# A change to a kernel

A Trainium2 kernel in raw Bass. Each change is traced through the code before it is run; then its result is given, and at the end why.

## The inputs

From the reference program:

~~~python
D_MODEL = 2048
BATCH = 1
SEQ = 256
DEPTH = 2
DIFF_HEADS = 6
DIFF_HD = 64
DIFF_VD = 2 * DIFF_HD
GLA_HEADS = 4
GLA_DK = 64
GLA_DV = 128
GLA_GATE_RANK = 16
GLA_TAU = 16.0
GLA_CHUNK = 64
MLA_HEADS = 6
MLA_Q_RANK = 512
MLA_KV_RANK = 256
MLA_NOPE = 128
MLA_ROPE = 64
MLA_VD = 128
ROPE_THETA = 10000.0
D_FF = 5632
Q_BLOCK = 128
EPS = 1e-6
IN_SPLIT_SIZES = (
    DIFF_HEADS * 2 * DIFF_HD,
    DIFF_HEADS * 2 * DIFF_HD,
    DIFF_HEADS * DIFF_VD,
    GLA_HEADS * GLA_DK,
    GLA_HEADS * GLA_DK,
    GLA_HEADS * GLA_DV,
    GLA_GATE_RANK,
    GLA_HEADS * GLA_DV,
    MLA_Q_RANK,
    MLA_KV_RANK,
    MLA_ROPE,
)
IN_COLS = sum(IN_SPLIT_SIZES)
MIX_WIDTH = DIFF_HEADS * DIFF_VD + GLA_HEADS * GLA_DV + MLA_HEADS * MLA_VD
kernel_name = "hybrid_diffattn_gla_mla_parallel_heads"
_drawn_inputs = setup_inputs
def setup_inputs(seed: int = 0) -> dict:
    key = jax.random.key(seed)
    ks = jax.random.split(key, 24)
    f32 = jnp.float32
    def w(k, shape, fan_in):
        return jax.random.normal(k, shape, f32) * (fan_in ** -0.5)
    def gain(k, shape):
        return 1.0 + 0.02 * jax.random.normal(k, shape, f32)
    return {
        "x": jax.random.normal(ks[0], (BATCH, SEQ, D_MODEL), f32),
        "positions": jnp.broadcast_to(jnp.arange(SEQ, dtype=jnp.int32), (BATCH, SEQ)),
        "attn_norm": gain(ks[1], (DEPTH, D_MODEL)),
        "w_in": w(ks[2], (DEPTH, D_MODEL, IN_COLS), D_MODEL),
        "diff_lambda_q1": 0.1 * jax.random.normal(ks[3], (DEPTH, DIFF_HD), f32),
        "diff_lambda_k1": 0.1 * jax.random.normal(ks[4], (DEPTH, DIFF_HD), f32),
        "diff_lambda_q2": 0.1 * jax.random.normal(ks[5], (DEPTH, DIFF_HD), f32),
        "diff_lambda_k2": 0.1 * jax.random.normal(ks[6], (DEPTH, DIFF_HD), f32),
        "diff_subln": gain(ks[7], (DEPTH, DIFF_VD)),
        "gla_gate_w": w(ks[8], (DEPTH, GLA_GATE_RANK, GLA_HEADS * GLA_DK), GLA_GATE_RANK),
        "gla_gate_b": 0.01 * jax.random.normal(ks[9], (DEPTH, GLA_HEADS * GLA_DK), f32),
        "gla_norm": gain(ks[10], (DEPTH, GLA_DV)),
        "mla_q_norm": gain(ks[11], (DEPTH, MLA_Q_RANK)),
        "mla_w_q_b": w(ks[12], (DEPTH, MLA_Q_RANK, MLA_HEADS * (MLA_NOPE + MLA_ROPE)), MLA_Q_RANK),
        "mla_kv_norm": gain(ks[13], (DEPTH, MLA_KV_RANK)),
        "mla_w_kv_b": w(ks[14], (DEPTH, MLA_KV_RANK, MLA_HEADS * (MLA_NOPE + MLA_VD)), MLA_KV_RANK),
        "w_out": w(ks[15], (DEPTH, MIX_WIDTH, D_MODEL), MIX_WIDTH),
        "ffn_norm": gain(ks[16], (DEPTH, D_MODEL)),
        "w_gate": w(ks[17], (DEPTH, D_MODEL, D_FF), D_MODEL),
        "w_up": w(ks[18], (DEPTH, D_MODEL, D_FF), D_MODEL),
        "w_down": w(ks[19], (DEPTH, D_FF, D_MODEL), D_FF),
        "final_norm": gain(ks[20], (D_MODEL,)),
    }
def setup_inputs(seed=0):
    import zlib
    import numpy as np
    out = dict(_drawn_inputs(seed))
    spreads = {}
    factors = {'diff_subln': 4.107,
     'gla_gate_b': 8.0,
     'gla_norm': 6.468,
     'mla_q_norm': 8.0,
     'mla_kv_norm': 8.0,
     'ffn_norm': 2.921,
     'final_norm': 2.873}
    for name, (base, spread) in spreads.items():
        noise = np.random.default_rng([zlib.crc32(name.encode()), seed]).standard_normal(out[name].shape)
        drawn = base * np.exp(spread * noise) if base else spread * noise
        out[name] = __import__('jax').numpy.asarray(drawn.astype(out[name].dtype))
    for name, factor in factors.items():
        out[name] = (out[name] * factor).astype(out[name].dtype)
    return out
~~~

## The kernel

This version passes the check below. Parts that the changes do not touch are left out, as marked.

~~~python
from contextlib import ExitStack
import numpy as np
import concourse.bass as bass
from concourse import mybir
F32 = mybir.dt.float32
F32R = mybir.dt.float32r
U8 = mybir.dt.uint8
I32 = mybir.dt.int32
ALU = mybir.AluOpType
ACT = mybir.ActivationFunctionType
AX = mybir.AxisListType
P = 128
D_MODEL, SEQ, DEPTH = 2048, 256, 2
DIFF_HEADS, DIFF_HD, DIFF_VD = 6, 64, 128
GLA_HEADS, GLA_DK, GLA_DV, GLA_RANK, GLA_TAU = 4, 64, 128, 16, 16.0
MLA_HEADS, MLA_Q_RANK, MLA_KV_RANK, MLA_NOPE, MLA_ROPE, MLA_VD = 6, 512, 256, 128, 64, 128
ROPE_THETA, D_FF, EPS = 10000.0, 5632, 1e-6
NT = SEQ // P
KT = D_MODEL // P
FT = D_FF // P
NCH = 512
FF_CHUNKS = D_FF // NCH
LEAD = 3
# ... lines 24 to 32 left out
IN_COLS = C_KR + MLA_ROPE
# ... lines 34 to 40 stand in the diff
U_FF = U_OUT + 4 * (D_MODEL // NCH)
U_DOWN = U_FF + 8 * FF_CHUNKS
DOWN_KT = [range(4 * u, 4 * u + 4) for u in range(8)] + [range(32 + 3 * u, 35 + 3 * u) for u in range(4)]
UNITS = U_DOWN + len(DOWN_KT) * (D_MODEL // NCH)
QUADS = UNITS // 4
# ... lines 46 to 51 left out
OUT_KT = [[6, 7, 8, 9], [10, 11, 12, 13], [14, 15, 0, 1], [2, 3, 4, 5]]
# ... lines 53 to 59 stand in the diff
    def put(n, *steps):
        at.setdefault(n, []).extend(steps)
# ... lines 62 to 71 left out
    put(23, ("gla_silu", 0))
    for h in range(MLA_HEADS):
        put(U_MLA + 2 * h, ("mla_q", h))
# ... lines 75 to 80 stand in the diff
        put(U_LATE + 4 * c + 3, ("evac", len(EARLY) + c))
# ... lines 82 to 107 stand in the diff
            "level_mm": lambda _: [6, 7], "rope_turn": lambda _: [4, 5],
            "head_scores": lambda j: [6] if j < MLA_HEADS else [6, 7], "head_turn": lambda _: [4],
            "head_out": lambda _: [5], "gla_out": lambda _: [6, 7], "diff_turn": lambda _: [4, 5],
# ... lines 111 to 124 left out
        for step in HOOKS[n]:
# ... lines 126 to 144 left out
A_GQT = A_QR + NT * 8 * MLA_ROPE
A_GKT = A_GQT + 2 * SEQ
A_B = A_GKT + 2 * SEQ
A_QL = A_B + 2 * SEQ
A_KL = A_QL + 2 * 2 * SEQ
A_ATT = A_KL + 2 * 2 * SEQ
A_CROSS = A_ATT + 2 * NT * 2 * P
# ... lines 152 to 156 left out
K_ID, K_INV, K_LAM, K_END = 0, P, P + MLA_ROPE // 2, P + MLA_ROPE // 2 + 2 * DEPTH
# ... lines 158 to 164 stand in the diff
            final_norm, consts, levels, causal, out):
    with ExitStack() as ctx:
        def sem(name):
            return ctx.enter_context(nc.semaphore(name))
# ... lines 169 to 180 left out
        p2 = arena("p2", [P, NT, P2], F32, A_P2)
# ... lines 182 to 190 left out
        gqt = arena("gqt", [P, 2, SEQ], F32, A_GQT)
        gkt = arena("gkt", [P, 2, SEQ], F32, A_GKT)
# ... lines 193 to 195 left out
        ql = arena("ql", [P, 2, 2, SEQ], F32, A_QL)
        kl = arena("kl", [P, 2, 2, SEQ], F32, A_KL)
# ... lines 198 to 203 left out
        lam_prod = arena("lam_prod", [P, 2 * DIFF_HD], F32, A_CROSS)
# ... lines 205 to 213 left out
        row_sb = place("row_sb", [P, W_END], F32, g_at)
# ... lines 215 to 218 left out
        held = place("held", [P, 2 * MLA_HEADS], F32, small_at + 64)
        lam2 = place("lam2", [P, 2], F32, small_at + 128)
# ... lines 221 to 243 left out
        esum = sb("esum", [P, 8], F32)
# ... lines 245 to 248 left out
        lo_made = [sem(f"lo_made{s}") for s in range(4)]
        used = [sem(f"used{s}") for s in range(4)]
        acc_out_act = [sem(f"acc_out_act{p}") for p in range(2)]
        acc_out_vec = [sem(f"acc_out_vec{p}") for p in range(2)]
        bank_full = {b: sem(f"bank_full{b}") for b in USES}
        bank_free = {b: sem(f"bank_free{b}") for b in USES}
        setup_in, rows_in, halves_made = sem("setup_in"), sem("rows_in"), sem("halves_made")
        consts_in = sem("consts_in")
        x_in = [sem(f"x_in{c}") for c in range(4)]
        squared = sem("squared")
        x_added = sem("x_added")
        ms_made, rstd_made = sem("ms_made"), sem("rstd_made")
        xn_act = sem("xn_act")
        xt_hi_made = sem("xt_hi_made")
        m_squared, qa_scaled = sem("m_squared"), sem("qa_scaled")
        qa_hi_made = sem("qa_hi_made")
        roped, rope_mul = sem("roped"), sem("rope_mul")
        kr_in = sem("kr_in")
        gate_neg, gate_ln, gate_silu = sem("gate_neg"), sem("gate_ln"), sem("gate_silu")
# ... lines 268 to 273 stand in the diff
        act_chain, vec_chain = sem("act_chain"), sem("vec_chain")
# ... lines 275 to 280 stand in the diff
            return pd[:, t, col:col + n] if col < C_GQ else p2c(t, col, n)
        def unit_shape(n):
            n %= UNITS
# ... lines 284 to 294 left out
        def _(sp):
            sp.dma_start(k_sb[:, :], consts).then_inc(consts_in, 16)
            for c in range(4):
                part = slice(c * NCH, (c + 1) * NCH)
                sp.dma_start(resid[:, :, part], x[:, part].rearrange("(t p) d -> p t d", p=P)).then_inc(x_in[c], 16)
# ... lines 300 to 318 left out
            with sp.Fori(0, DEPTH) as layer:
# ... lines 320 to 342 left out
                with sp.Fori(0, FF_CHUNKS) as f:
                    for i in range(8):
                        w = w_gate if i < 4 else w_up
                        load(quad(U_FF + i) + 2 * f, U_FF + i,
                             halves_of(w, layer, range(4 * (i % 4), 4 * (i % 4) + 4), f * NCH, NCH))
                for c in range(4):
# ... lines 349 to 355 stand in the diff
            for t in range(NT):
# ... lines 357 to 360 left out
        def _(pe):
            pe.wait_ge(consts_in, 16)
            with pe.Fori(0, DEPTH) as layer:
                def need(s, per_layer, k):
                    pe.wait_ge(s, layer * per_layer + k)
# ... lines 366 to 370 left out
                def projected_by_now(chunks):
                    parity, r = chunk_round(chunks - 1)
                    need(acc_out_act[parity], R_OUT, r + 1)
                    need(acc_out_vec[parity], R_OUT, r + 1)
# ... lines 375 to 406 left out
                def norm_turn(which, rounds):
                    for r in rounds:
                        need(x_added, 16, (0 if which == "norm1" else 8) + NT * (r // 2 + 1))
                        b = 4 + r % 4
                        ps = bank_taken((which, r), b)
                        for i in range(2):
                            for t in range(NT):
                                kt = 2 * r + i
                                mm = transpose(ps[:, i * SEQ + t * P:i * SEQ + (t + 1) * P], resid[:, t, kt * P:(kt + 1) * P])
                        mm.then_inc(bank_full[b], 1)
# ... lines 417 to 471 left out
                def level_mm(i):
# ... lines 473 to 478 left out
                    for par in range(2):
                        ps = bank_taken(("level_mm", i), 6 + par)
                        rows_ = slice(par * 64, par * 64 + 64)
                        for g in range(2):
# ... lines 483 to 486 left out
                            for t in range(NT):
                                at = (t * 2 + g) * P
# ... lines 489 to 501 left out
                def rope_turn(_):
                    need(roped, 1, 1)
                    for b in range(2):
# ... lines 505 to 509 left out
                                               qr[:, t, 2 * pair:2 * pair + 2, :].rearrange("p a b -> p (a b)"))
# ... lines 511 to 517 stand in the diff
                            for t in range(NT):
                                col = part * DIFF_QK + (3 * g + h) * P
                                mm = transpose(ps[:, k * SEQ + t * P:k * SEQ + (t + 1) * P], pd[:, t, col:col + P])
                        mm.then_inc(bank_full[b], 1)
                def head_scores(j):
                    key = ("head_scores", j)
                    if j < MLA_HEADS:
                        if j == 0:
                            copied(("rope_turn", 0), 4)
                            copied(("rope_turn", 0), 5)
                            for parity in range(2):
                                need(acc_out_act[parity], R_OUT, R_LATE)
                        ps = bank_taken(key, 6)
                        r = slice(64 * (j % 2), 64 * (j % 2) + 64)
                        for t in range(NT):
                            dst = ps[:, t * P:t * P + (t + 1) * P]
                            n = (t + 1) * P
                            pe.matmul(dst, qnt[:, j, t * P:n], knt[:, j, 0:n], start=True, stop=False)
                            mm = pe.matmul(dst, qrt[r, j // 2, t * P:n], qrt[r, 3, 0:n], start=False, stop=True)
                        mm.then_inc(bank_full[6], 1)
                        return
                    h = j - MLA_HEADS
                    copied(("diff_turn", 2 * (h // 3) + 1), 4)
                    copied(("diff_turn", 2 * (h // 3) + 1), 5)
                    for branch in range(2):
                        ps = bank_taken(key, 6 + branch)
                        r = slice(64 * branch, 64 * branch + 64)
                        for t in range(NT):
                            n = (t + 1) * P
                            mm = pe.matmul(ps[:, t * P:t * P + n], dqt[r, h % 3, t * P:n], dkt[r, h % 3, 0:n],
                                           start=True, stop=True)
                        mm.then_inc(bank_full[6 + branch], 1)
                def head_turn(j):
# ... lines 551 to 558 left out
                def head_out(j):
                    copied(("head_turn", j), 4)
# ... lines 561 to 567 stand in the diff
                        return pd[:, t, C_DV + (j - MLA_HEADS) * P:C_DV + (j - MLA_HEADS + 1) * P]
                    ps, p = bank_taken(("head_out", j), 5), pt[PT_OF[j]]
# ... lines 570 to 572 left out
                def mix_turn(kt0):
# ... lines 574 to 589 left out
                steps = {"qa_turn": qa_turn, "gla_turn": gla_turn, "gla_logits": gla_logits, "level_mm": level_mm,
                         "gla_out": gla_out, "rope_turn": rope_turn, "diff_turn": diff_turn, "head_scores": head_scores,
                         "head_turn": head_turn, "head_out": head_out, "mix_turn": mix_turn}
                def hook(n):
# ... lines 594 to 600 stand in the diff
                        if c == 0:
                            for r in (2 * u, 2 * u + 1):
# ... lines 603 to 610 stand in the diff
                        mla_unit(h, kv)
                        hook(U_MLA + 2 * h + kv)
                for c in range(len(LATE)):
# ... lines 614 to 618 left out
                for pair in range(2):
                    acc_taken(0, R_OUT + pair)
                    acc_taken(1, R_OUT + pair)
                    for i in range(8):
                        if pair == 0 and i % 2 == 0:
                            for kt0 in {kt - kt % 2 for kt in OUT_KT[i // 2]}:
                                copied(("mix_turn", kt0), 4 + kt0 // 2 % 2)
# ... lines 626 to 632 stand in the diff
                        pe.wait_ge(bank_free[b], layer * USES[b] + ROUND[("ff_turn", 0)][b] + f + 1)
# ... lines 634 to 639 left out
                def ff_chunk(f, first):
                    for half in range(2):
                        acc_taken(half, R_FF, not first, f)
                        for u in range(4):
                            if first and half == 0:
                                for r in (2 * u, 2 * u + 1):
# ... lines 646 to 653 stand in the diff
                with pe.Fori(1, FF_CHUNKS) as f:
# ... lines 655 to 665 left out
        def _(act):
            count = [0]
            def link(ins):
                count[0] += 1
                ins.then_inc(act_chain, 1)
                return count[0]
# ... lines 672 to 678 left out
            def round_unit(quad, n):
                s = n % 4
# ... lines 681 to 687 stand in the diff
                def need(s, per_layer, k):
                    act.wait_ge(s, layer * per_layer + k)
                def bank_in(key, b):
# ... lines 691 to 701 left out
                                       accum_out=ssq[:, t, c:c + 1]).then_inc(squared, 1)
# ... lines 703 to 708 stand in the diff
                                           scale=gain(g0 + 2 * r + i)).then_inc(xt_hi_made, 1)
                    squares_of(3, 8 * seen)
# ... lines 711 to 721 left out
                def qa_rms(_):
                    need(acc_out_vec[1], R_OUT, 1)
                    need(acc_out_act[1], R_OUT, 1)
                    for t in range(NT):
                        for i, (col, n) in enumerate(((C_QA, MLA_Q_RANK), (C_KVA, MLA_KV_RANK))):
                            at, m = 4 * i + t * n // SEQ, n // SEQ
                            act.activation(qnt[:, at:at + m, :].rearrange("p a b -> p (a b)"), p2c(t, col, n), ACT.Square,
                                           accum_out=m_ss[:, 2 * i + t:2 * i + t + 1]).then_inc(m_squared, 1)
                def qa_turn(b):
                    ps = bank_in(("qa_turn", b), 4 + b)
                    for i in range(2):
                        act.activation(qa_hi[:, 2 * b + i, :], ps[:, i * SEQ:(i + 1) * SEQ], ACT.Copy,
                                       scale=gain(G_QA + 2 * b + i)).then_inc(qa_hi_made, 1)
# ... lines 735 to 740 left out
                def gla_turn(_):
# ... lines 742 to 744 left out
                    act.activation(gqt[:, :, :].rearrange("p a b -> p (a b)"), ps[:, :], ACT.Copy,
                                   scale=GLA_DK ** -0.5).then_inc(bank_free[4], 1)
                def gla_decay(_):
# ... lines 748 to 751 left out
                def gla_silu(_):
                    need(acc_out_vec[1], R_OUT, 3)
# ... lines 754 to 762 stand in the diff
                       .then_inc(bank_free[4], 1)
                def diff_turn(i):
                    dst = dkt if i % 2 else dqt
# ... lines 766 to 772 stand in the diff
                        act.activation(lam2e[:, :], lam2[:, :], ACT.Exp).then_inc(lam_exp, 1)
                    need(masked, HEADS, j + 1)
                    for branch in range(1 if j < MLA_HEADS else 2):
                        for t in range(NT):
                            k = 4 * (j % 2) + 2 * branch + t
                            part = e_of(j)[branch][:, t * P:t * P + (t + 1) * P]
                            last = act.activation(part, part, ACT.Exp, bias=nmx[:, k:k + 1], scale=scale,
                                                  accum_out=esum[:, k:k + 1])
                    last.then_inc(exped, 1)
                def head_turn(j):
                    ps = bank_in(("head_turn", j), 4)
                    act.activation(pt[PT_OF[j]][:, :], ps[:, 0:3 * P], ACT.Copy).then_inc(bank_free[4], 1)
                def mix_turn(kt0):
                    ps = bank_in(("mix_turn", kt0), 4 + kt0 // 2 % 2)
# ... lines 787 to 798 stand in the diff
                    if n >= U_OUT and (n - U_OUT) % 8 >= 6 and n < U_FF - 1:
# ... lines 800 to 806 left out
                def ff_chunk(f, first):
                    for i in range(8):
# ... lines 809 to 811 left out
                        if i == 3:
                            if first:
                                need(rstd_made, len(POW), POW["norm2"] + 1)
                            act.wait_ge(used[3], layer * QUADS + (U_FF + 3) // 4 + 2 + 2 * f)
                            for t in range(NT):
                                act.activation(act_sb[:, t, :], bank[t][:, :], ACT.Silu, scale=rstd_x[:, t:t + 1]).then_inc(silu_made, 1)
                ff_chunk(0, True)
                with act.Fori(1, FF_CHUNKS) as f:
# ... lines 820 to 826 stand in the diff
                        squares_of(i // len(DOWN_KT), 16)
# ... lines 828 to 833 left out
            act.activation(xn[:, 1, :], resid[:, 1, :], ACT.Copy, scale=rstd_x[:, 1:2]).then_inc(xn_act, 1)
            assert count[0] == ACT_LINKS, count[0]
        @block.gpsimd
        def _(pool):
            pool.memset(halves[:, :], -0.5).then_inc(halves_made, 1)
            pool.wait_ge(halves_made, 1)
            with pool.Fori(0, DEPTH) as layer:
                def need(s, per_layer, k):
                    pool.wait_ge(s, layer * per_layer + k)
# ... lines 843 to 846 left out
                for n in range(U_FF):
                    for name, arg in HOOKS.get(n, []):
                        if name == "qa_rms":
                            power("mla", 4)
                        if name == "gla_rms":
# ... lines 852 to 866 stand in the diff
                            need(waves, 1, 1)
# ... lines 868 to 873 left out
                            pool.tensor_tensor(turn4[:, :, :, :], b, cos, ALU.mult).then_inc(rope_mul, 1)
# ... lines 875 to 878 left out
        def _(vec):
            count = [0]
            def rest_of_unit(quad, n):
                s = n % 4
                kts, cols = unit_shape(n)
                vec.wait_ge(hi_made[s], quad + 1)
                vec.tensor_tensor(w_lo[s][:, 0:kts * cols], stage[s][:, 0:kts * cols],
                                  w_hi[s][:, 0:kts * cols].bitcast(F32), ALU.subtract).then_inc(lo_made[s], 1)
            for i, free in enumerate([*used, *bank_free.values()]):
                vec.memset(mx[:, i:i + 1], 0.0).then_inc(free, 1)
            for c in range(4):
                vec.wait_ge(x_in[c], 16)
                vec.memset(esum[:, c:c + 1], 1.0).then_inc(x_added, NT)
            vec.wait_ge(consts_in, 16)
            vec.wait_ge(setup_in, 64)
# ... lines 894 to 900 stand in the diff
                    vec.wait_ge(s, layer * per_layer + k)
                def link(ins):
                    count[0] += 1
                    ins.then_inc(vec_chain, 1)
                    need(vec_chain, VEC_LINKS, count[0])
# ... lines 906 to 919 left out
                def scaled(n, width, of):
                    vec.tensor_scalar(ms[:, 0:n], of, 1.0 / width, EPS, ALU.mult, ALU.add).then_inc(ms_made, 1)
# ... lines 922 to 927 stand in the diff
                            kt = 2 * r + i
                            ins = vec.scalar_tensor_tensor(xt_lo[:, kt, :], ps[:, i * SEQ:(i + 1) * SEQ], gain(g0 + kt),
                                                           xt_hi[:, kt, :].bitcast(F32), ALU.mult, ALU.subtract)
                        ins.then_inc(bank_free[4 + r % 4], 1)
                    vec.wait_ge(squared, layer * 16 + 8 * seen + 8)
# ... lines 933 to 967 left out
                def qa_turn(b):
                    ps = bank_in(("qa_turn", b), 4 + b)
                    need(qa_hi_made, 6, 2 * b + 2)
                    for i in range(2):
                        k = 2 * b + i
                        ins = vec.scalar_tensor_tensor(qa_lo[:, k, :], ps[:, i * SEQ:(i + 1) * SEQ], gain(G_QA + k),
# ... lines 974 to 983 left out
                def gla_turn(_):
                    ps = bank_in(("gla_turn", 0), 5)
                    vec.tensor_copy(gkt[:, :, :].rearrange("p a b -> p (a b)"), ps[:, :]).then_inc(bank_free[5], 1)
# ... lines 987 to 995 left out
                def gla_decay(_):
# ... lines 997 to 1001 left out
                    link(ins)
                    link(vec.memset(att[:, :, :, :, :].rearrange("p a b c d -> p (a b c d)"), 0.0))
# ... lines 1004 to 1016 stand in the diff
                        ps = masked_bank_in(("level_mm", i), 6 + par)
# ... lines 1018 to 1031 left out
                def gla_rms(_):
# ... lines 1033 to 1036 left out
                def gla_gated(_):
# ... lines 1038 to 1040 left out
                    for t in range(NT):
# ... lines 1042 to 1046 left out
                        ins = vec.tensor_tensor(p2c(t, C_GV, NCH), p2c(t, C_GV, NCH), p2c(t, C_GO, NCH), ALU.mult)
                    ins.then_inc(gla_mixed, 1)
                def rope(_):
                    need(acc_out_vec[0], R_OUT, R_LATE)
                    vec.tensor_copy(qr[:, :, 6, :], p2[:, :, C_KR - C_GQ:C_KR - C_GQ + 64]).then_inc(kr_in, 1)
# ... lines 1052 to 1055 left out
                def rope_turn(_):
# ... lines 1057 to 1070 stand in the diff
                    mla = j < MLA_HEADS
                    for branch in range(1 if mla else 2):
                        ps = masked_bank_in(("head_scores", j), 6 + branch)
                        for t in range(NT):
                            k, n = 4 * (j % 2) + 2 * branch + t, (t + 1) * P
                            ins = vec.tensor_tensor_reduce(e_of(j)[branch][:, t * P:t * P + n], ps[:, t * P:t * P + n],
                                                           caus_sb[:, 2 * P - n:2 * P], 1.0, NEG * 4, ALU.add, ALU.max,
                                                           mx[:, k:k + 1])
                        ins.then_inc(bank_free[6 + branch], 1)
                    for b in (6,) if mla else (6, 7):
                        copied(("head_scores", j), b)
# ... lines 1082 to 1090 stand in the diff
                        link(vec.tensor_tensor(lam[:, :], lam2e[:, 0:1], lam2e[:, 1:2], ALU.subtract))
                        l0 = k_sb[:, bass.ds(K_LAM + 2 * layer, 1)]
                        link(vec.tensor_tensor(lam[:, :], lam[:, :], l0, ALU.add))
                    link(vec.reciprocal(rsum[:, :], esum[:, k]))
                    link(vec.tensor_scalar(rsum[:, 2:4], rsum[:, 2:4], lam[:, 0:1], None, ALU.mult))
                    for t in range(NT):
                        b = e_of(j)[1][:, t * P:t * P + (t + 1) * P]
                        ins = vec.tensor_scalar(b, b, rsum[:, 2 + t:3 + t], None, ALU.mult)
                    link(ins)
                    for t in range(NT):
                        a, b = (x[:, t * P:t * P + (t + 1) * P] for x in e_of(j))
                        ins = vec.scalar_tensor_tensor(a, a, rsum[:, t:t + 1], b, ALU.mult, ALU.subtract)
                    ins.then_inc(probs_made, 1)
# ... lines 1104 to 1109 stand in the diff
                        ins.then_inc(bank_free[5], 1)
# ... lines 1111 to 1114 left out
                def diff_rms(g):
# ... lines 1116 to 1123 left out
                def diff_scale(g):
                    need(rstd_made, len(POW), POW[f"diff{g}"] + 1)
                    for t in range(NT):
# ... lines 1127 to 1130 left out
                        ins = vec.tensor_tensor(o, o, w, ALU.mult)
                    ins.then_inc(diff_mixed, 1)
                def mix_turn(kt0):
                    b = 4 + kt0 // 2 % 2
                    ps = bank_in(("mix_turn", kt0), b)
                    order = [6, 8, 10, 12, 14, 0, 2, 4].index(kt0)
# ... lines 1137 to 1140 left out
                steps = {"evac": evac, "angles": angles_made, "qa_rms": qa_rms, "qa_scale": qa_scale, "qa_turn": qa_turn, "mla_q": mla_q,
# ... lines 1142 to 1148 stand in the diff
                    for t in range(NT):
                        part = resid[:, t, c * NCH:(c + 1) * NCH]
                        vec.tensor_tensor(part, bank[2 * parity + t][:, :], part, ALU.add)\
# ... lines 1152 to 1158 stand in the diff
                    if n >= U_OUT and (n - U_OUT) % 8 >= 6:
# ... lines 1160 to 1162 left out
                def ff_turn(f):
                    for b in (4, 5):
                        vec.wait_ge(bank_full[b], layer * USES[b] + ROUND[("ff_turn", 0)][b] + f + 1)
                        vec.wait_ge(ft_hi_made, layer * (2 * FF_CHUNKS) + 2 * f + b - 3)
                        at = bass.ds(f * 4 + 2 * (b - 4), 2)
# ... lines 1168 to 1170 left out
                def ff_chunk(f, first):
                    for i in range(8):
# ... lines 1173 to 1175 left out
                        if i == 7:
                            if first:
                                need(rstd_made, len(POW), POW["norm2"] + 1)
                            vec.wait_ge(used[3], layer * QUADS + (U_FF + 7) // 4 + 2 + 2 * f)
# ... lines 1180 to 1185 left out
                with vec.Fori(1, FF_CHUNKS) as f:
# ... lines 1187 to 1193 stand in the diff
                        c = i // len(DOWN_KT)
# ... lines 1195 to 1197 left out
            vec.tensor_reduce(ms[:, 0:NT], ssq[:, :, :], AX.X, ALU.add).then_inc(vec_chain, 1)
            vec.wait_ge(vec_chain, DEPTH * VEC_LINKS + 1)
            vec.tensor_scalar(ms[:, 0:NT], ms[:, 0:NT], 1.0 / D_MODEL, EPS, ALU.mult, ALU.add).then_inc(ms_made, 1)
# ... lines 1201 to 1205 left out
            vec.tensor_tensor(xn[:, 1, :], xn[:, 1, :], last_gain[:, :], ALU.mult).then_inc(out_made, 1)
# ... lines 1207 to 1220 left out
    for layer in range(DEPTH):
        first = 0.8 - 0.6 * np.exp(-0.3 * layer)
        consts[:, K_LAM + 2 * layer:K_LAM + 2 * layer + 2] = first, 1.0 - first
    key, query = np.arange(P)[:, None], np.arange(P)[None, :]
    levels = np.zeros((P, len(LEVELS), P), np.float32)
    for i, size in enumerate(LEVELS):
# ... lines 1227 to 1249 left out
~~~

## The check

Each version is built for the chip and then run in the instruction-level simulator with its race detector on. The run must end, and the outputs must be finite and agree with the reference within bounds. A version can fail by a data race, a semaphore race, a deadlock, NaN or inf, wrong values, a read of memory that it has not written, or a refusal by the build. The simulator fills memory that was never written with NaN and refuses most reads of bytes that still belong to an earlier tile.

## Change 1, to the kernel above

~~~diff
--- before.py
+++ after.py
@@ -34,7 +34,7 @@
 DIFF_QK = DIFF_HEADS * 2 * DIFF_HD
 G3 = 3 * 2 * DIFF_HD
 EARLY = [(C_QA, MLA_Q_RANK), (C_KVA, IN_COLS - C_KVA), (C_GQ, NCH), (C_GV, NCH), (C_GR, 272), (C_GR + 272, 256)]
-LATE = [(part + g * G3, G3) for g in range(2) for part in (0, DIFF_QK, 2 * DIFF_QK)]
+LATE = [(part + g * G3, G3) for g in range(2) for part in (0, DIFF_QK)] + [(2 * DIFF_QK + g * G3, G3) for g in range(2)]
 U_MLA = 4 * len(EARLY)
 U_LATE = U_MLA + 2 * MLA_HEADS
 U_OUT = U_LATE + 4 * len(LATE)
@@ -53,7 +53,9 @@
 LEVELS = [64, 32, 16, 8, 4, 2, 1, 0]
 N_LEVELS = 1 + len(LEVELS)
 HEADS = MLA_HEADS + DIFF_HEADS
-SCORES_AT = [41, 42, 43, 44, 45, 46, 48, 50, 52, 57, 58, 60]
+SCORES_AT = [40, 41, 42, 43, 44, 45, 47, 49, 51, 54, 56, 58]
+TURN_AT = [n + 2 for n in SCORES_AT[:MLA_HEADS]] + [n + 3 for n in SCORES_AT[MLA_HEADS:]]
+OUT_AT = [n + 3 for n in SCORES_AT[:MLA_HEADS]] + [56, 57, 58, 60, 61, 62]
 PT_OF = [0] * MLA_HEADS + [j % 3 for j in range(DIFF_HEADS)]
 def hooks():
     at = {}
@@ -75,6 +77,7 @@
         put(U_MLA + 2 * h + 1, ("mla_kv", h))
     for i in range(N_LEVELS - 1):
         put(24 + 2 * i, ("level_prep", i))
+        put(25 + 2 * i, ("level_exp", i))
     for i in range(N_LEVELS):
         put(27 + 2 * i, ("level_mm", i))
     for c in range(len(LATE)):
@@ -82,26 +85,29 @@
     put(36, ("rope", 0))
     put(39, ("rope_turn", 0))
     put(45, ("gla_out", 0))
-    put(46, ("gla_rms", 0))
+    put(46, ("gla_rms", 0), ("lambdas", 0))
     put(47, ("gla_gated", 0))
     put(59, ("mix_turn", 6), ("mix_turn", 8))
     put(60, ("mix_turn", 10))
     put(61, ("mix_turn", 12))
     put(62, ("mix_turn", 14))
     put(63, ("mix_turn", 0))
+    for i, n in enumerate((44, 45, 52, 53)):
+        put(n, ("diff_turn", i))
     for j in range(HEADS):
-        put(SCORES_AT[j] + 3, ("head_out", j))
-        put(SCORES_AT[j] + 2, ("head_turn", j))
+        put(OUT_AT[j], ("head_out", j))
+        put(TURN_AT[j], ("head_turn", j))
+        put(SCORES_AT[j] + 2, ("head_norm", j))
+        put(SCORES_AT[j] + 1, ("head_exp", j))
         put(SCORES_AT[j], ("head_scores", j))
-    for i, n in enumerate((46, 47, 53, 56)):
-        at[n] = [("diff_turn", i)] + at.get(n, [])
-    put(56, ("diff_rms", 0))
-    put(57, ("diff_scale", 0))
-    put(64, ("diff_rms", 1), ("diff_scale", 1))
-    put(65, ("mix_turn", 2), ("mix_turn", 4))
-    order = {"head_out": 1, "head_turn": 2, "head_scores": 3}
-    for n in at:
-        at[n].sort(key=lambda step: order.get(step[0], 0 if step[0] != "diff_rms" and step[0] != "diff_scale" else 4))
+    put(58, ("diff_rms", 0))
+    put(60, ("diff_scale", 0))
+    put(62, ("diff_rms", 1))
+    put(63, ("diff_scale", 1))
+    put(64, ("mix_turn", 2), ("mix_turn", 4))
+    order = ["", "head_out", "head_turn", "head_norm", "head_exp", "head_scores", "diff_rms", "diff_scale"]
+    for steps in at.values():
+        steps.sort(key=lambda step: order.index(step[0]) if step[0] in order else 0)
     return at
 HOOKS = hooks()
 BANKS_OF = {"qa_turn": lambda b: [4 + b], "gla_turn": lambda _: [4, 5, 6], "gla_logits": lambda _: [7],
@@ -158,7 +164,7 @@
 G_ATTN, G_FFN, G_QA, G_KVA, G_BIAS, G_END = 0, KT, 2 * KT, 2 * KT + 4, 2 * KT + 6, 2 * KT + 8
 W_SUB, W_GLA, W_LAM, W_END = 0, P, 2 * P, 2 * P + 4 * DIFF_HD
 NEG = -1e30
-ACT_LINKS, VEC_LINKS = 1, 73
+ACT_LINKS, VEC_LINKS = 1, 67
 TWO_PI = [6.28125, 0.0019350051879882812, 3.0199159819e-07]
 ROUNDER = 12582912.0
 def program(nc, x, positions, w_in, w_q_b, w_kv_b, w_out, w_gate, w_up, w_down, gate_w, gains, rows,
@@ -268,6 +274,7 @@
         span_made, decay_made, level_made = sem("span_made"), sem("decay_made"), sem("level_made")
         gla_mixed, diff_mixed = sem("gla_mixed"), sem("diff_mixed")
         masked, exped, probs_made = sem("masked"), sem("exped"), sem("probs_made")
+        sums_inverted = sem("sums_inverted")
         lam_dot, lam_exp = sem("lam_dot"), sem("lam_exp")
         silu_made, act_made, ft_hi_made = sem("silu_made"), sem("act_made"), sem("ft_hi_made")
         positions_made, angles, waves = sem("positions_made"), sem("angles"), sem("waves")
@@ -275,6 +282,8 @@
         out_made, stored = sem("out_made"), sem("stored")
         def e_of(j):
             return (e[j % 2],) if j < MLA_HEADS else e[2 * (j % 2):2 * (j % 2) + 2]
+        def decay_of(i):
+            return p2[:, :, SEQ * (i % 2):SEQ * (i % 2) + SEQ]
         def p2c(t, col, n):
             return p2[:, t, col - C_GQ:col - C_GQ + n]
         def projected(t, col, n):
@@ -349,7 +358,7 @@
                     for i, kts in enumerate(DOWN_KT):
                         n = U_DOWN + len(DOWN_KT) * c + i
                         load(quad(n), n, halves_of(w_down, layer, kts, c * NCH, NCH))
-            for n in range(LEAD):
+            for n in range(LEAD - 1):
                 load(DEPTH * QUADS, n, halves_of(w_in, 0, range(4 * n, 4 * n + 4), EARLY[0][0], EARLY[0][1]))
             sp.wait_ge(act_made, DEPTH * FF_CHUNKS * NT)
             sp.dma_start(last_gain[:, :], final_norm.to_broadcast([P, D_MODEL])).then_inc(setup_in, 16)
@@ -511,7 +520,7 @@
                         mm.then_inc(bank_full[4 + b], 1)
                 def diff_turn(i):
                     g, part = i // 2, i % 2
-                    projected_by_now(7 + 3 * g + part)
+                    projected_by_now(7 + i)
                     for b, heads in ((4, (0, 1)), (5, (2,))):
                         ps = bank_taken(("diff_turn", i), b)
                         for k, h in enumerate(heads):
@@ -561,7 +570,7 @@
                     if j == 0:
                         need(acc_out_vec[1], R_OUT, R_LATE)
                     if j in (MLA_HEADS, MLA_HEADS + 3):
-                        projected_by_now(9 + 3 * ((j - MLA_HEADS) // 3))
+                        projected_by_now(11 + (j - MLA_HEADS) // 3)
                     def v(t):
                         if j < MLA_HEADS:
                             return mv[:, t, j, :]
@@ -594,7 +603,7 @@
                     for name, arg in HOOKS.get(n, []):
                         if name in steps:
                             steps[name](arg)
-                norm_turn("norm1", range(4))
+                norm_turn("norm1", range(KT // 4))
                 for c in range(len(EARLY)):
                     acc_taken(c % 2, c // 2)
                     for u in range(4):
@@ -603,8 +612,8 @@
                                 copied(("norm1", r), 4 + r % 4)
                         n = 4 * c + u
                         unit(n, range(4 * u, 4 * u + 4), c % 2, xt_hi, xt_lo, u == 0, u == 3)
-                        if c == 0 and u < 2:
-                            norm_turn("norm1", (2 * u + 4, 2 * u + 5))
+                        if n == 0:
+                            norm_turn("norm1", range(KT // 4, KT // 2))
                         hook(n)
                 for h in range(MLA_HEADS):
                     for kv in range(2):
@@ -626,7 +635,7 @@
                         n = U_OUT + 8 * pair + i
                         unit(n, OUT_KT[i // 2], i % 2, xt_hi, xt_lo, i < 2, i >= 6)
                         hook(n)
-                norm_turn("norm2", range(4))
+                norm_turn("norm2", range(KT // 4))
                 def ff_turn(f):
                     pe.wait_ge(act_made, layer * (FF_CHUNKS * NT) + NT * f + NT)
                     for b in (4, 5):
@@ -646,8 +655,8 @@
                                     copied(("norm2", r), 4 + r % 4)
                             unit(U_FF + 4 * half + u, range(4 * u, 4 * u + 4), half, xt_hi, xt_lo, u == 0, u == 3,
                                  turn=2 * f)
-                            if first and half == 0 and u < 2:
-                                norm_turn("norm2", (2 * u + 4, 2 * u + 5))
+                            if first and half == 0 and u == 0:
+                                norm_turn("norm2", range(KT // 4, KT // 2))
                             if half == 0 and u == 1 and not first:
                                 ff_turn(f - 1)
                 ff_chunk(0, True)
@@ -681,7 +690,7 @@
                 kts, cols = unit_shape(n)
                 act.wait_ge(full[s], (quad + 1) * 32)
                 act.activation(w_hi[s][:, 0:kts * cols], stage[s][:, 0:kts * cols], ACT.Copy).then_inc(hi_made[s], 1)
-            for n in range(LEAD):
+            for n in range(LEAD - 1):
                 round_unit(0, n)
             act.wait_ge(setup_in, 64)
             with act.Fori(0, DEPTH) as layer:
@@ -703,6 +712,9 @@
                 def norm(which, seen):
                     g0 = G_ATTN if which == "norm1" else G_FFN
                     for r in range(KT // 2):
+                        if r == KT // 4:
+                            n = (U_FF if seen else 0) + LEAD - 1
+                            round_unit(layer * QUADS + n // 4, n)
                         ps = bank_in((which, r), 4 + r % 4)
                         for i in range(2):
                             act.activation(xt_hi[:, 2 * r + i, :], ps[:, i * SEQ:(i + 1) * SEQ], ACT.Copy,
@@ -754,9 +766,9 @@
                     need(acc_out_act[1], R_OUT, 3)
                     for t in range(NT):
                         act.activation(p2c(t, C_GO, NCH), p2c(t, C_GO, NCH), ACT.Silu).then_inc(gate_silu, 1)
-                def level_prep(i):
+                def level_exp(i):
                     need(span_made, N_LEVELS - 1, i + 1)
-                    act.activation(p2[:, :, 0:SEQ], p2[:, :, 0:SEQ], ACT.Exp, scale=1.0 / GLA_TAU).then_inc(decay_made, 1)
+                    act.activation(decay_of(i), decay_of(i), ACT.Exp, scale=1.0 / GLA_TAU).then_inc(decay_made, 1)
                 def rope_turn(_):
                     ps = bank_in(("rope_turn", 0), 4)
                     act.activation(qrt[:, 0:2, :].rearrange("p a b -> p (a b)"), ps[:, :], ACT.Copy)\
@@ -766,7 +778,7 @@
                     ps = bank_in(("diff_turn", i), 4)
                     act.activation(dst[:, 0:2, :].rearrange("p a b -> p (a b)"), ps[:, :], ACT.Copy)\
                        .then_inc(bank_free[4], 1)
-                def head_scores(j):
+                def head_exp(j):
                     scale = (MLA_NOPE + MLA_ROPE) ** -0.5 if j < MLA_HEADS else DIFF_HD ** -0.5
                     if j == MLA_HEADS:
                         need(lam_dot, 1, 1)
@@ -787,12 +799,13 @@
                     act.activation(xt_hi[:, kt0:kt0 + 2, :].rearrange("p a b -> p (a b)"), ps[:, :], ACT.Copy)\
                        .then_inc(xt_hi_made, 2)
                 steps = {"evac": evac, "angles": angles_made, "qa_rms": qa_rms, "qa_turn": qa_turn, "mla_q": mla_q, "mla_kv": mla_kv,
-                         "gla_turn": gla_turn, "gla_decay": gla_decay, "gla_silu": gla_silu, "level_prep": level_prep,
-                         "rope_turn": rope_turn, "diff_turn": diff_turn, "head_scores": head_scores,
+                         "gla_turn": gla_turn, "gla_decay": gla_decay, "gla_silu": gla_silu, "level_exp": level_exp,
+                         "rope_turn": rope_turn, "diff_turn": diff_turn, "head_exp": head_exp,
                          "head_turn": head_turn, "mix_turn": mix_turn}
                 norm("norm1", 0)
                 for n in range(U_FF):
-                    round_unit(layer * QUADS + (n + LEAD) // 4, n + LEAD)
+                    if n < U_FF - 1:
+                        round_unit(layer * QUADS + (n + LEAD) // 4, n + LEAD)
                     for name, arg in HOOKS.get(n, []):
                         if name in steps:
                             steps[name](arg)
@@ -820,7 +833,8 @@
                     ff_chunk(f, False)
                 for n in range(U_DOWN, UNITS):
                     i = n - U_DOWN
-                    round_unit(layer * QUADS + (n + LEAD) // 4, n + LEAD)
+                    if n < UNITS - 1:
+                        round_unit(layer * QUADS + (n + LEAD) // 4, n + LEAD)
                     if i == 1:
                         ff_turn(FF_CHUNKS - 1)
                     if i % len(DOWN_KT) == len(DOWN_KT) - 1 and n < UNITS - 1:
@@ -852,15 +866,15 @@
                             power("gla", 8)
                         if name == "diff_rms":
                             power(f"diff{arg}", 6)
-                        if name == "level_prep":
+                        if name == "level_exp":
                             need(decay_made, N_LEVELS - 1, arg + 1)
                             if arg == 0:
                                 for b in (4, 5):
                                     need(bank_free[b], USES[b], ROUND[("gla_turn", 0)][b] + 2)
                             if arg >= 2:
                                 need(bank_full[7], USES[7], ROUND[("level_mm", arg - 2)][7] + 1)
-                            pool.tensor_tensor(ql[:, arg % 2], gqt[:, :, :], p2[:, :, 0:SEQ], ALU.mult)
-                            pool.tensor_tensor(kl[:, arg % 2], gkt[:, :, :], p2[:, :, 0:SEQ], ALU.mult)\
+                            pool.tensor_tensor(ql[:, arg % 2], gqt[:, :, :], decay_of(arg), ALU.mult)
+                            pool.tensor_tensor(kl[:, arg % 2], gkt[:, :, :], decay_of(arg), ALU.mult)\
                                 .then_inc(level_made, 1)
                         if name == "rope":
                             need(kr_in, 1, 1)
@@ -894,7 +908,7 @@
             vec.tensor_copy(lev_sb[:, :, :], levels_in[:, :, :])
             vec.tensor_copy(pos_f[:, :], pos_i[:, :]).then_inc(positions_made, 1)
             vec.wait_ge(positions_made, 1)
-            for n in range(LEAD):
+            for n in range(LEAD - 1):
                 rest_of_unit(0, n)
             with vec.Fori(0, DEPTH) as layer:
                 def need(s, per_layer, k):
@@ -922,6 +936,9 @@
                 def norm(which, seen):
                     g0 = G_ATTN if which == "norm1" else G_FFN
                     for r in range(KT // 2):
+                        if r == KT // 4:
+                            n = (U_FF if seen else 0) + LEAD - 1
+                            rest_of_unit(layer * QUADS + n // 4, n)
                         ps = bank_in((which, r), 4 + r % 4)
                         need(xt_hi_made, 48, 32 * seen + 2 * r + 2)
                         for i in range(2):
@@ -1004,13 +1021,13 @@
                 def level_prep(i):
                     size = SEQ // 2 if i == 0 else LEVELS[i - 1]
                     b = logs[:, :, :].rearrange("p g (n w) -> p g n w", w=2 * size)
-                    o = p2[:, :, 0:SEQ].rearrange("p g (n w) -> p g n w", w=2 * size)
-                    if i:
-                        need(level_made, N_LEVELS - 1, i)
+                    o = decay_of(i).rearrange("p g (n w) -> p g n w", w=2 * size)
+                    if i > 1:
+                        need(level_made, N_LEVELS - 1, i - 1)
                     nb = SEQ // (2 * size)
                     mid = b[:, :, :, size - 1:size].to_broadcast([P, 2, nb, 2 * size])
                     link(vec.tensor_tensor(o, b, mid, ALU.subtract))
-                    vec.scalar_tensor_tensor(p2[:, :, 0:SEQ], p2[:, :, 0:SEQ], -1.0, p2[:, :, 0:SEQ], ALU.mult, ALU.min)\
+                    vec.scalar_tensor_tensor(decay_of(i), decay_of(i), -1.0, decay_of(i), ALU.mult, ALU.min)\
                        .then_inc(span_made, 1)
                 def level_mm(i):
                     for par in range(2):
@@ -1057,14 +1074,13 @@
                     ps = bank_in(("rope_turn", 0), 5)
                     vec.tensor_copy(qrt[:, 2:4, :].rearrange("p a b -> p (a b)"), ps[:, :])\
                        .then_inc(bank_free[5], 1)
+                def lambdas(_):
+                    need(rows_in, 32, 32)
+                    link(vec.tensor_tensor(lam_prod[:, :], row_sb[:, W_LAM:W_LAM + P], row_sb[:, W_LAM + P:W_LAM + 2 * P],
+                                           ALU.mult))
+                    vec.tensor_reduce(lam2[:, :], lam_prod[:, :].rearrange("p (a b) -> p a b", a=2), AX.X, ALU.add)\
+                       .then_inc(lam_dot, 1)
                 def diff_turn(i):
-                    if i == 0:
-                        need(rows_in, 32, 32)
-                        prod = lam_prod[:, :]
-                        link(vec.tensor_tensor(prod, row_sb[:, W_LAM:W_LAM + P], row_sb[:, W_LAM + P:W_LAM + 2 * P],
-                                               ALU.mult))
-                        vec.tensor_reduce(lam2[:, :], prod.rearrange("p (a b) -> p a b", a=2), AX.X, ALU.add)\
-                           .then_inc(lam_dot, 1)
                     ps = bank_in(("diff_turn", i), 5)
                     vec.tensor_copy((dkt if i % 2 else dqt)[:, 2, :], ps[:, 0:SEQ]).then_inc(bank_free[5], 1)
                 def head_scores(j):
@@ -1082,9 +1098,12 @@
                     scale = (MLA_NOPE + MLA_ROPE) ** -0.5 if mla else DIFF_HD ** -0.5
                     k = slice(4 * (j % 2), 4 * (j % 2) + (2 if mla else 4))
                     vec.tensor_scalar(nmx[:, k], mx[:, k], -scale, None, ALU.mult).then_inc(masked, 1)
+                def head_norm(j):
+                    mla = j < MLA_HEADS
+                    k = slice(4 * (j % 2), 4 * (j % 2) + (2 if mla else 4))
                     need(exped, HEADS, j + 1)
                     if mla:
-                        link(vec.reciprocal(held[:, 2 * j:2 * j + 2], esum[:, k]))
+                        vec.reciprocal(held[:, 2 * j:2 * j + 2], esum[:, k]).then_inc(sums_inverted, 1)
                         return
                     if j == MLA_HEADS:
                         need(lam_exp, 1, 1)
@@ -1104,6 +1123,7 @@
                 def head_out(j):
                     ps = bank_in(("head_out", j), 5)
                     if j < MLA_HEADS:
+                        need(sums_inverted, MLA_HEADS, j + 1)
                         for t in range(NT):
                             ins = vec.tensor_scalar(mv[:, t, j, :], ps[:, t * P:(t + 1) * P], held[:, 2 * j + t:2 * j + t + 1],
                                                     None, ALU.mult)
@@ -1142,7 +1162,7 @@
                          "mla_kv": mla_kv, "gla_turn": gla_turn, "gla_logits": gla_logits, "gla_decay": gla_decay,
                          "level_prep": level_prep, "level_mm": level_mm, "gla_out": gla_out, "gla_rms": gla_rms,
                          "gla_gated": gla_gated, "rope": rope, "rope_turn": rope_turn, "diff_turn": diff_turn,
-                         "head_scores": head_scores, "head_out": head_out, "diff_rms": diff_rms,
+                         "head_norm": head_norm, "lambdas": lambdas, "head_scores": head_scores, "head_out": head_out, "diff_rms": diff_rms,
                          "diff_scale": diff_scale, "mix_turn": mix_turn}
                 def add_to_resid(c, parity, n):
                     complete(n)
@@ -1152,7 +1172,8 @@
                            .then_inc(x_added, 1)
                 norm("norm1", 0)
                 for n in range(U_FF):
-                    rest_of_unit(layer * QUADS + (n + LEAD) // 4, n + LEAD)
+                    if n < U_FF - 1:
+                        rest_of_unit(layer * QUADS + (n + LEAD) // 4, n + LEAD)
                     for name, arg in HOOKS.get(n, []):
                         if name in steps:
                             steps[name](arg)
@@ -1187,7 +1208,8 @@
                     ff_chunk(f, False)
                 for n in range(U_DOWN, UNITS):
                     i = n - U_DOWN
-                    rest_of_unit(layer * QUADS + (n + LEAD) // 4, n + LEAD)
+                    if n < UNITS - 1:
+                        rest_of_unit(layer * QUADS + (n + LEAD) // 4, n + LEAD)
                     if i == 1:
                         ff_turn(FF_CHUNKS - 1)
                     if i % len(DOWN_KT) == len(DOWN_KT) - 1:
~~~

### Trace

1. Hunks in order.
   - `LATE` order becomes q0, k0, q1, k1, v0, v1.
   - New `SCORES_AT`, `TURN_AT`, `OUT_AT`; new steps `level_exp`, `head_exp`, `head_norm`, `lambdas`; `diff_turn`, `diff_rms`, `diff_scale` and the last `mix_turn` move, with a new sort.
   - `VEC_LINKS` 73→67; semaphore `sums_inverted`; `decay_of(i)`, two halves of `p2[:, :, 0:512]`.
   - The tail load and the first roundings fall to `LEAD - 1`; unit 2 and unit `U_FF + 2` are rounded inside `norm`, and the loops skip their last trip.
   - PE: `projected_by_now` arguments; norm rounds 4..7 all come after the first unit (banks 4..7).
   - ACT, pool, vector: the split steps, `level_made` wait lowered by one, `held` guarded by `sums_inverted`.

2. Constants: `U_MLA`=24, `U_LATE`=36, `U_OUT`=60, `U_FF`=76, `U_DOWN`=164, `UNITS`=212, `QUADS`=53. Late evacuations fall at 39, 43, 47, 51, 55, 59.

3. Rounding pipeline. Is any unit skipped or done twice? Layer 0 begins with units 0, 1; `norm("norm1", 0)` at r=4 does n=2 with quad `layer * 53`; trip n=0 does unit 3. Trip 74 does 77, trip 75 skips, and norm2 does 78 with quad offset 19 = 78//4. The `ff_chunk` rounding lines are left out and unchanged; the next needed is 79. Trip 210 does 213, unit 1 of the next layer; 211 skips; the next norm1 does unit 2 under the next layer's quad. The tail load supplies units 0 and 1 of layer `DEPTH`, exactly what trips 209 and 210 consume. Closed.

4. Can the move block PE? PE transposes rounds 0..3, runs unit 0 (rounded beforehand, needing r=0,1 copied), then rounds 4..7. ACT and vector finish r=0..3, round unit 2, then wait for r=4. Unit 2's slot was last used by unit 210 (or 74 for 78), which PE has passed. Unit 1 needs r=2,3 and unit 2 needs r=4,5, all issued by then. No cycle.

5. Late chunks. `diff_turn` 0..3 at 44, 45, 52, 53 ask for chunks 7..10, that is indices 6..9: q0, k0, q1, k1, evacuated at 39, 43, 47, 51. The source column `part * DIFF_QK + (3 * g + h) * P` matches. `head_out` 6 at 56 asks `11` (v0, 55); `head_out` 9 at 60 asks `12` (v1, 59). Every chunk still has width `G3`. The loader's column lines are left out.

6. `dqt`/`dkt` reuse: heads 6, 7, 8 are scored at 47, 49, 51 before the rewrite at 52 and 53, whose copies wait on the PE's bank fills. The Trainium skill says matmuls start and complete in program order, so the reads are over. Heads 9..11 score at 54, 56, 58. The arena addresses of `dqt` and `e` are left out; of the printed neighbours, `gqt` and `gkt` are last used by `level_mm` 8 at 43, `ql` and `kl` by `level_mm` 7 at 41, all before 44. `att` and `cross` are read at 45, so an overlap with those cannot be excluded by printed lines, nor is one shown.

7. `lam_prod` at `A_CROSS`: does it overwrite `cross` before `gla_out` (45)? `lambdas` runs on vector at 46 after vector's own `gla_out` step at 45, which consumes the PE result in banks 6 and 7. `head_exp(6)` at 48 waits `lam_dot`; `head_norm(6)` at 49 waits `lam_exp`. Ordered.

8. Score buffers `e`. Scores at 40..45, 47, 49, 51, 54, 56, 58; turns at 42..47, 50, 52, 54, 57, 59, 61. First reuse: head 2 at 42, with `head_turn(0)` sorted earlier in 42. Head 6 needs e[0], e[1]: `head_turn(4)` at 46, `head_turn(5)` at 47 before its scores. Head 8 at 51 follows turn 6 at 50; head 9 at 54 follows turn 7 at 52; head 11 at 58 follows turn 9 at 57. Vector writes only after the later PE fill. Closed.

9. `nmx`, `mx`, `esum` are indexed by `j % 2`. The wait `need(exped, HEADS, j + 1)` left `head_scores`; is `nmx` overwritten early? Scores for j follow `head_norm(j-2)`: at 42 norm 0 then scores 2; at 51 scores 8 after norm 6 at 49; at 58 norm 10 and scores 11, with norm 9 at 56. In reverse, `head_exp(j)` overwrites `esum` only after `masked` j+1, raised on vector after the reciprocal of j-2. The Trainium skill calls the vector queue strict FIFO, and a held-back pipeline flush separates its operations; the masked increment also follows `copied(("head_scores", j), b)`. Closed.

10. The reciprocal lost `link`, six times a layer: 73-6=67. The read moves to `head_out` at S+3, behind `need(sums_inverted, MLA_HEADS, j + 1)`; the raise is at S+2. Six raises a layer match the multiplier. The same-engine stale-read danger the Trainium skill measures is thus covered. The `lambdas` product keeps its link.

11. `pt`: MLA turn j+1 and out j share a hook, out sorted first. Diff: pt[0] read at 56, rewritten at 57; pt[1] 57, then 59; pt[2] 58, then 61. Turns need probabilities at norm times 49, 51, 53, 56, 58, 60, all before 50, 52, 54, 57, 59, 61.

12. `decay_of`. Odd levels use p2 columns 256..511, the gk columns; `gkt` comes from PE transposes, and vector's `gla_turn` copy of bank 5 precedes `level_prep`. Level 2 waits `level_made` 1 (pool finished level 0); level 7 waits 6 (level 5 finished), the same half each time. ACT waits `span_made`, pool waits `decay_made`. Both pool multiplications read before the one `level_made` rise; pool cores finishing order is carried by that completion. Pool order around `rope` at 36 is level 5, rope, level 6; vector at 36 does `level_prep(6)` needing `level_made` 5, which is level 4, then raises `kr_in`. No cycle.

13. Step waits across engines: can ACT or vector hold PE? At hook n they first round n+3, whose slot unit n-1 has freed, so this rounding does not block a PE wait at hook m if its producer sits at m+1 or sooner. Turn 0 at 42 needs exp at 41; turn 11 at 61 needs norm at 60; both earlier. Shared banks 4..7 are taken in one list order by all engines.

14. Tail: `diff_rms(0)` at 58 sorts after `head_out(8)`; scale at 60; `diff_rms(1)` at 62 after `head_out(11)`; scale at 63. `mix_turn(0)` at 63 uses heads 0, 1, scaled at 60; `mix_turn(2)`, `(4)` at 64 follow. Units 64 and 66 consume them after 63 and 64. The `ms` reuse at 62 follows the `rstd_made` wait at 60. Hidden scratch in `diff_rms` cannot be examined.

15. Weighing. No printed line yields a fault. The riskiest new access is the alternating decay half over live projection columns, closed by `need(level_made, N_LEVELS - 1, i - 1)` and the `gla_turn` bank wait; next is `held`, closed by `sums_inverted`. What remains is hidden arena overlap. The forecast is a pass.

Verdict before the run: it passes the check (chance of passing: 84 in 100).

### Result

The version passed the check.

## Why change 1 passed

A near version read memory that it had not written, or went out of bounds:

~~~text
RuntimeError: Attempt to read data for sbuf tensor cross_73 (id: 31) accessed memory that's potentially conflicting with
  - lam_prod_76 (line 183, 
~~~

From that version to this one (the hunks that bear on the fault; 4 others are left out):

~~~diff
--- before.py
+++ after.py
@@ -86,5 +86,5 @@
     put(39, ("rope_turn", 0))
     put(45, ("gla_out", 0))
-    put(46, ("gla_rms", 0))
+    put(46, ("gla_rms", 0), ("lambdas", 0))
     put(47, ("gla_gated", 0))
     put(59, ("mix_turn", 6), ("mix_turn", 8))
@@ -1074,12 +1075,11 @@
                     vec.tensor_copy(qrt[:, 2:4, :].rearrange("p a b -> p (a b)"), ps[:, :])\
                        .then_inc(bank_free[5], 1)
+                def lambdas(_):
+                    need(rows_in, 32, 32)
+                    link(vec.tensor_tensor(lam_prod[:, :], row_sb[:, W_LAM:W_LAM + P], row_sb[:, W_LAM + P:W_LAM + 2 * P],
+                                           ALU.mult))
+                    vec.tensor_reduce(lam2[:, :], lam_prod[:, :].rearrange("p (a b) -> p a b", a=2), AX.X, ALU.add)\
+                       .then_inc(lam_dot, 1)
                 def diff_turn(i):
-                    if i == 0:
-                        need(rows_in, 32, 32)
-                        prod = lam_prod[:, :]
-                        link(vec.tensor_tensor(prod, row_sb[:, W_LAM:W_LAM + P], row_sb[:, W_LAM + P:W_LAM + 2 * P],
-                                               ALU.mult))
-                        vec.tensor_reduce(lam2[:, :], prod.rearrange("p (a b) -> p a b", a=2), AX.X, ALU.add)\
-                           .then_inc(lam_dot, 1)
                     ps = bank_in(("diff_turn", i), 5)
                     vec.tensor_copy((dkt if i % 2 else dqt)[:, 2, :], ps[:, 0:SEQ]).then_inc(bank_free[5], 1)
@@ -1162,5 +1163,5 @@
                          "level_prep": level_prep, "level_mm": level_mm, "gla_out": gla_out, "gla_rms": gla_rms,
                          "gla_gated": gla_gated, "rope": rope, "rope_turn": rope_turn, "diff_turn": diff_turn,
-                         "head_norm": head_norm, "head_scores": head_scores, "head_out": head_out, "diff_rms": diff_rms,
+                         "head_norm": head_norm, "lambdas": lambdas, "head_scores": head_scores, "head_out": head_out, "diff_rms": diff_rms,
                          "diff_scale": diff_scale, "mix_turn": mix_turn}
                 def add_to_resid(c, parity, n):
~~~

The easiest place to break is the scratch `lam_prod`, placed at `A_CROSS`, the name of the region that `cross` fills for the GLA output. `diff_turn` 0 moved from 46 to 44, ahead of `put(45, ("gla_out", 0))`. Had the products stayed inside it, vector would write them at 44 while `cross` was still to be read at 45.

The near version did that under `if i == 0:`. Its message names the pair: a read of `cross_73` against `lam_prod_76`. The reader is likely the `gla_out` matmul; the message is cut short.

The line that holds is `put(46, ("gla_rms", 0), ("lambdas", 0))`, with `lambdas` defined apart and listed in vector's `steps`. Vector reaches it after its own `gla_out` step, whose banks 6 and 7 are filled by PE. The old kernel was protected by `diff_turn` 0 standing at 46.

Rule, from code and message: a shared region may be rewritten only after its last reader is done. The later readers stay on time: `head_exp(6)` at 48 waits `lam_dot`, and `head_norm(6)` at 49 waits `lam_exp`. The `sums_inverted` lines are a separate edit, with 73-6=67 links.

On a chip. No chip run of this version is shown, and a pass in the simulator leaves that open.

The trace in hindsight. The forecast was right. Step 7 decided it: it asked exactly the near version's question and closed it by 46 after 45. It rests on vector's `gla_out` body, which is left out; `BANKS_OF` and vector's `steps` support it.

Step 9 is false in "a held-back pipeline flush separates its operations": the VectorE page says that a next operation which is not held starts earlier. The strict queue order and the `copied` wait remain for that step.

Step 10 is false in "The read moves to `head_out`": the diff shows the read of `held` already standing in `head_out`, at `SCORES_AT[j] + 3` before and after. What moves is the reciprocal, from `head_scores` to `head_norm`; the `sums_inverted` wait before the read is new, and the conclusion stands.

Steps 5, 6, 12 and 14 touch left-out loader, arena and scratch lines. The pass settles, for the simulator only, step 6's doubt over `dqt` and `dkt` overlapping `att` or `cross`, and step 14's over `diff_rms` scratch.

To carry over. When a step moves earlier in a hook schedule, list every scratch it writes, find which buffers share that arena offset, and compare its new position with their last reader's.
